# A change to a kernel

A Trainium2 kernel in raw Bass. Each change is traced through the code before it is run; then its result is given, and at the end why.

## The inputs

From the reference program:

~~~python
D_MODEL = 1024
BATCH = 1
SEQ = 256
DEPTH = 2
F32 = jnp.float32
EPS = 1e-6
MEM_LEN = 256
MAX_POS_OFFSET = 1024
SSM_WIDTH = 512
SSM_GROUP = 16
SSM_GROUPS = SSM_WIDTH // SSM_GROUP
SSM_STATE = 64
DT_MIN = 1e-3
DT_MAX = 1e-1
ATT_HEAD_DIM = 64
ATT_SLOTS = 4
DIL_PAIRS = ((128, 1), (512, 4), (2048, 16))
N_DIL = len(DIL_PAIRS)
ATT_HEADS = ATT_SLOTS * N_DIL
ATT_WIDTH = ATT_HEADS * ATT_HEAD_DIM
ATT_OUT = ATT_SLOTS * ATT_HEAD_DIM
BLOCK = 128
ROPE_THETA = 10000.0
X_HEADS = 4
X_HEAD_DIM = 128
X_WIDTH = X_HEADS * X_HEAD_DIM
N_BRANCH = 3
IN_COLS = SSM_WIDTH + 3 * ATT_WIDTH + X_WIDTH + N_BRANCH * D_MODEL
D_FF = 2816
N_EXPERTS = 8
TOP_K = 2
D_FF_EXPERT = 3584
N_DENSE = (DEPTH + 1) // 2
N_MOE = DEPTH // 2
kernel_name = 'hybrid_s5_dilated_memory_moe_block'
~~~

The reference program's inputs, by name, type and shape:

~~~text
x: float32 [1, 256, 1024]
mem: float32 [1, 256, 1024]
positions: int32 [1, 256]
norm_mix: float32 [2, 1024]
w_in: float32 [2, 1024, 6400]
ssm_a_re: float32 [2, 32, 64]
ssm_a_im: float32 [2, 32, 64]
ssm_log_dt: float32 [2, 32]
ssm_b_re: float32 [2, 32, 64, 16]
ssm_b_im: float32 [2, 32, 64, 16]
ssm_c_re: float32 [2, 32, 16, 64]
ssm_c_im: float32 [2, 32, 16, 64]
ssm_d: float32 [2, 512]
ssm_w_glu: float32 [2, 512, 1024]
w_ssm_out: float32 [2, 512, 1024]
att_q_norm: float32 [2, 64]
att_k_norm: float32 [2, 64]
w_att_out: float32 [2, 256, 1024]
norm_mem: float32 [2, 1024]
w_mem_kv: float32 [2, 1024, 1024]
mem_q_norm: float32 [2, 128]
mem_k_norm: float32 [2, 128]
w_mem_out: float32 [2, 512, 1024]
w_o: float32 [2, 1024, 1024]
norm_ffn: float32 [2, 1024]
ffn_w_gate: float32 [1, 1024, 2816]
ffn_w_up: float32 [1, 1024, 2816]
ffn_w_down: float32 [1, 2816, 1024]
moe_w_router: float32 [1, 1024, 8]
moe_w_gate: float32 [1, 8, 1024, 3584]
moe_w_up: float32 [1, 8, 1024, 3584]
moe_w_down: float32 [1, 8, 3584, 1024]
~~~

## The kernel

This version passes the check below. Parts that the changes do not touch are left out, as marked.

~~~python
import math
from contextlib import ExitStack
import numpy as np
import concourse.bass as bass
from concourse import mybir
F32 = mybir.dt.float32
F32R = mybir.dt.float32r
I32 = mybir.dt.int32
ALU = mybir.AluOpType
ACT = mybir.ActivationFunctionType
AX = mybir.AxisListType
P = 128
# ... lines 13 to 21 left out
def decoder_trunk(nc, x_in, mem_in, positions, norm_mix, w_in, a_re, a_im, log_dt, b_re, b_im,
# ... lines 23 to 28 left out
    C = SEQ // P
# ... lines 30 to 33 left out
    SSM = GROUPS * GCH
    KS = SSM // P
# ... lines 36 to 38 left out
    HD = g_q.shape[1]
    SLOTS = w_att_out.shape[1] // HD
    DIL = (1, 4, 16)
    SPAN = 128
    NG = len(DIL)
    HEADS = NG * SLOTS
    AW = HEADS * HD
    XD = g_mq.shape[1]
    XW = w_mem_kv.shape[2] // 2
    XH = XW // XD
    Q0, K0, V0, MQ0, GATE0 = SSM, SSM + AW, SSM + 2 * AW, SSM + 3 * AW, SSM + 3 * AW + XW
# ... lines 50 to 52 left out
    assert SEQ == MEM == 2 * P and 2 * STATE == P and L == 2 and HD == 64 and XD == P
# ... lines 54 to 68 left out
    def sem(name):
        if name not in sems:
            sems[name] = ctx.enter_context(nc.semaphore(name))
        return sems[name]
    def buffers(stack):
        return lambda name, shape, dt=F32: stack.enter_context(nc.sbuf_tensor(name, shape, dt))
    with ctx:
        sb = buffers(ctx)
        ps = ctx.enter_context(nc.psum_tensor("ps", [P, 8, BANK], F32))
# ... lines 78 to 98 left out
        before = sb("before", [P, P])
        ramp_i = sb("ramp_i", [P, SEQ], I32)
        ramp = sb("ramp", [P, SEQ])
        NPAR = 3 * L * KD + L * KS + 2 * L
# ... lines 103 to 105 left out
        dsk = par[:, 3 * L * KD:3 * L * KD + L * KS].rearrange("p (l q) -> p l q", l=L)
# ... lines 107 to 115 left out
        gqk = sb("gqk", [P, L, 2, HD])
        rope = sb("rope", [P, 2, C, HD // 2])
# ... lines 118 to 122 left out
        soT_hi = renamed("soT_hi", [P, KS, SEQ], F32R)
        mem_lo = renamed("mem_lo", [P, KD, MEM], F32R)
        uT = mb("uT", [P, KS, SEQ])
        soT_lo = renamed("soT_lo", [P, KS, SEQ], F32R)
        gT = mb("gT", [P, KS, SEQ])
# ... lines 128 to 130 left out
        gT_hi = renamed("gT_hi", [P, KS, SEQ], F32R)
        bT = mb("bT", [P, NJ // 4, 2, P])
        gT_lo = renamed("gT_lo", [P, KS, SEQ], F32R)
# ... lines 134 to 136 left out
        rgain = mb("rgain", [P, 2, 2, C, HD])
        spT = mb("spT", [P, 12, NJ])
        dt16 = mb("dt16", [NJ, 2])
        rqk = mb("rqk", [P, C, 2 * HEADS])
        rqk2 = mb("rqk2", [P, C, 2 * HEADS])
# ... lines 142 to 150 left out
        invf = eb("invf", [P, HD // 2])
        ang = eb("ang", [P, C, HD // 2])
        turns = eb("turns", [P, C, HD // 2])
        eb("hole", [P, BANK - (2 * C + 1) * HD // 2])
# ... lines 155 to 173 left out
        qkT = lb("qkT", [P, 2, HEADS // 2, SEQ])
        turned = renamed("turned", [P, 2, C, AW], F32)
# ... lines 176 to 240 left out
        oatt = z[:, :, Q0:Q0 + SLOTS * HD]
# ... lines 242 to 294 left out
        SSM_COLS = 6
# ... lines 296 to 298 left out
        ATT_UNITS = C * SLOTS
# ... lines 300 to 302 left out
        assert Q0 + AW <= 3 * BANK and Q0 + 2 * AW <= 4 * BANK and MQ0 + XW <= 7 * BANK
        FILL = [(t, i) for t in range(SSM_COLS + 1, IN_FULL - 1) for i in range(2)][1:]
# ... lines 305 to 314 left out
        assert (SSM_COLS + 1) * BANK >= GATE0 and len(FILL) == UNITS + 2
        BATCHES = (("h", KD // 2), ("ssm", 1), ("b", 2), ("b2", 2), ("c", 2), ("u", KS // 2), ("qk", HEADS // 2), ("mem_qk", XH),
# ... lines 317 to 346 left out
        def _(sp):
# ... lines 348 to 363 left out
            for g, n in ((ssm_d, L * KS), (g_mq, L), (g_mk, L)):
# ... lines 365 to 443 left out
        def _(pool):
            built = sem("pool_chain")
            n = [0]
            def chain(ins):
                n[0] += 1
                ins.then_inc(built, 1)
                pool.wait_ge(built, n[0])
# ... lines 451 to 510 left out
            for i in range(HD // 2):
                nc.gpsimd.memset(invf[:, i:i + 1], float(np.float32(10000.0) ** np.float32(-i / (HD // 2))))
# ... lines 513 to 528 left out
            for l in range(L):
                for qk, g in enumerate((g_q, g_k)):
                    pool.dma_start(gqk[:, l, qk, :], g[l:l + 1, :].to_broadcast([P, HD])).then_inc(params, 16)
# ... lines 532 to 536 left out
            for l in range(L):
# ... lines 538 to 543 left out
                for v in range(NV):
# ... lines 545 to 551 left out
                    if v == 3:
                        rsqrt_mean(flat(rqk2), flat(rqk), HD, (sem("qk_squared"), l + 1), sem("qk_rs"))
# ... lines 554 to 568 left out
        def _(pe):
# ... lines 570 to 634 left out
            def mixer(l):
# ... lines 636 to 670 left out
                part(n, 1, 2, inputs_split, KT)
                if l == 0:
                    for r in range(2):
                        batch([c_raws[0][:, r, q, :] for q in range(4)])
                def scan_inputs():
                    pe.wait_ge(sem("columns_used"), acc[0])
                    for q in range(0, KS, 2):
                        batch([z[:, c, (q + i) * P:(q + i + 1) * P] for i in range(2) for c in range(C)])
                in_halves = [(t, i) for t in range(1, SSM_COLS + 2) for i in range(2)]
                def in_half(k, between=None):
                    t, i = in_halves[k]
                    part(n_in + 2 * t, i, 2, inputs_split, KT, between=between)
                def step_of(t, shape):
                    return t.rearrange(shape, m=2)
                def direct_matrix():
                    pe.wait_ge(sem("mT_zero"), l + 1)
                    if l > 0:
                        pe.wait_ge(sem("bu_used"), NV * l + 1)
                    for j in range(NJ):
                        o = 32 * (j % 4)
                        for r in range(2):
                            last = nc.tensor.matmul(ps[o:o + 32, 6, j // 4 * 32:j // 4 * 32 + 32], b_bars[l][:, r, j, :],
                                                    cT[:, j, r, :], start=r == 0, stop=r == 1, skip_group_check=True)
                    last.then_inc(sem("direct_done"), 1)
                def rotated_input(v):
                    if v == l:
                        pe.wait_ge(sem("mT_ready"), l + 1)
                    if v > 0:
                        pe.wait_ge(sem("bu_used"), NV * l + v)
                    if v >= 2:
                        pe.wait_ge(sem("y_used"), KS * l + v - 1)
                    for r in range(2):
                        col = SEQ + r * HALF
                        for late in range(2):
                            for s, j in enumerate(visit_groups(v)):
                                o = 32 * s
                                u = step_of(uT[o:o + 32, j // 4, :], "p (k m) -> p m k")
                                if late:
                                    last = nc.tensor.matmul(ps[:, 4 + s, col + 1:col + HALF], bT2[o:o + 32, j // 4, r, :],
                                                            u[:, 1, 0:HALF - 1], start=False, stop=True,
                                                            skip_group_check=True)
                                else:
                                    last = nc.tensor.matmul(ps[:, 4 + s, col:col + HALF], bT[o:o + 32, j // 4, r, :],
                                                            u[:, 0, :], start=True, stop=False, skip_group_check=True)
                    last.then_inc(sem("bu_done"), 1)
                def direct_output(v):
                    if v < NV - 1:
                        pe.wait_ge(sem("bu_used"), NV * l + v + 2)
                    nc.tensor.matmul(step_of(ps[:, 6 + v % 2, 0:SEQ], "p (k m) -> p m k")[:, 1, :], mT[:, v, :],
                                     step_of(uT[:, v, :], "p (k m) -> p m k")[:, 1, :], start=True, stop=False,
                                     skip_group_check=True)
                def state_output(v):
                    direct_output(v)
                    if v == 0:
                        pe.wait_ge(sem("second_output_ready"), l + 1)
                    pe.wait_ge(sem("states_ready"), NV * l + v + 1)
                    for m, by in enumerate((cT, cT2)):
                        for r in range(2):
                            for s, j in enumerate(visit_groups(v)):
                                y = step_of(ps[32 * s:32 * s + 32, 6 + v % 2, 0:SEQ], "p (k m) -> p m k")[:, m, :]
                                last = nc.tensor.matmul(y, by[:, j, r, :], wv[v % 2][:, s, r, :], start=False,
                                                        stop=r == 1, skip_group_check=True)
                    last.then_inc(sem("y_done"), 1)
                in_half(0, scan_inputs)
                pe.wait_ge(sem("transposed_used"), tr[0])
                if l == 0:
                    direct_matrix()
                    in_half(1)
                    rotated_input(0)
                else:
                    rotated_input(0)
                    in_half(1)
                    direct_matrix()
                for k in range(2, 2 * SSM_COLS):
                    in_half(k)
                    if k in INPUT_AFTER[l]:
                        rotated_input(INPUT_AFTER[l].index(k) + 1)
                    if k in OUTPUT_AFTER[l]:
                        state_output(OUTPUT_AFTER[l].index(k))
# ... lines 750 to 760 stand in the diff
                def scores(u):
                    if u >= ATT_UNITS:
                        c, hd = (u - ATT_UNITS) // 2, (u - ATT_UNITS) % 2 * 2
                        for i in range(2):
                            last = nc.tensor.matmul(ps[:, 4, i * MEM:(i + 1) * MEM], qmT[:, hd + i, c * P:(c + 1) * P],
                                                    kmT[:, hd + i, :], start=True, stop=True)
                        return last
                    c, s = u // SLOTS, u % SLOTS
                    nk = (c + 1) * P
                    for g in range(NG):
                        hd = g * SLOTS + s
                        o = HD * (hd % 2)
                        bank, col = 4 + g * nk // BANK, g * nk % BANK
                        last = nc.tensor.matmul(ps[:, bank, col:col + nk], qkT[o:o + HD, 0, hd // 2, c * P:(c + 1) * P],
                                                qkT[o:o + HD, 1, hd // 2, 0:nk], start=True, stop=True)
                    return last
                def blocks_of(u):
                    return 4 if u >= ATT_UNITS else NG * (u // SLOTS + 1)
                def transpose_probs(u):
                    for b in range(blocks_of(u)):
                        nc.tensor.transpose(ps[:, 6 + b // 4, b % 4 * P:(b % 4 + 1) * P],
                                            pr[:, u % 2, b * P:(b + 1) * P], ident[:])
                def weigh_values(u):
                    nb = blocks_of(u)
                    for b in range(nb):
                        if u >= ATT_UNITS:
                            hd, kc = (u - ATT_UNITS) % 2 * 2 + b // 2, b % 2
                            o, v = 2 * P + b // 2 * XD, kv[:, kc, XW + hd * XD:XW + (hd + 1) * XD]
                            first, end = kc == 0, kc == 1
                        else:
                            c, s = u // SLOTS, u % SLOTS
                            g, kc = b // (c + 1), b % (c + 1)
                            o, vo = 2 * P, V0 + (g * SLOTS + s) * HD
                            v = z[:, kc, vo:vo + HD]
                            first, end = b == 0, b == nb - 1
                        last = nc.tensor.matmul(ps[:, 5, o:o + v.shape[1]], pT[:, b * P:(b + 1) * P], v,
                                                start=first, stop=end, skip_group_check=True)
                    return last
                def narrow_rows(c, weights=None):
                    pair, width = 2 * (acc[0] % 2), COLS - IN_FULL * BANK
                    if weights is None:
                        pe.wait_ge(sem("columns_used"), acc[0] - 1)
                        weights = split_weights(n_in + LAST_IN + 2, width, 1)
                    w_hi, w_lo = weights
                    for k in range(KD):
                        if c == 0 and k == KD // 2:
                            split_half(2)
                        t = slice(c * P, (c + 1) * P)
                        last = split_product(ps[:, pair + c, 0:width], inputs_split[0][:, k, t], inputs_split[1][:, k, t],
                                             w_hi[:, k, :], w_lo[:, k, :], k == 0, k == KD - 1)
                    if c == C - 1:
                        acc[0] += 1
                        last.then_inc(sem("columns_done"), 1)
                    return weights
                for s in range(UNITS + 2):
                    if s >= 1:
                        pe.wait_ge(sem("slot_used"), (UNITS + 2) * l + s)
                    if 1 <= s <= UNITS:
                        pe.wait_ge(sem("probs_ready"), UNITS * l + s)
                    if s >= 2:
                        pe.wait_ge(sem("probsT_ready"), UNITS * l + s - 1)
                    if 1 <= s <= UNITS:
                        transpose_probs(s - 1)
                    if s >= 2:
                        last = weigh_values(s - 2)
                    if s < UNITS:
                        last = scores(s)
                    last.then_inc(sem("slot_done"), 1)
                    if s < len(FILL):
                        t, i = FILL[s]
                        if t == "glu":
                            if i == 0:
                                pe.wait_ge(sem("glu_operand_ready"), l + 1)
                            part(n_in + GLU_TILE + i, 0, 1, gTs, KS)
                        elif t == "transposes":
                            pe.wait_ge(sem("glu_done"), l + 1)
                            pe.wait_ge(sem("columns_used"), acc[0] - 1)
                            pair = 2 * (acc[0] % 2)
                            for q in range(KS):
# ... lines 840 to 846 left out
                        elif t == "out":
                            pe.wait_ge(sem("columns_used"), COL_TILES * l + SOUT_COL)
                            part(n_in + OUT_TILE, 0, 1, soT, KS)
# ... lines 850 to 858 left out
                part(n + 1, 0, 1, soT, KS)
# ... lines 860 to 873 left out
                part(n + 3, 0, 1, omT, KS)
                part(n + 4, 0, 1, omT, KS, between=lambda: block_pairs(merged, 0, KT, (sem("merged_ready"), 2 * l + 1)))
# ... lines 876 to 1102 left out
        def _(act):
            emptied = [0]
            cols = [0]
            def from_batch(moves):
                act.wait_ge(sem("transposed"), emptied[0] + 1)
                for dst, src, scale in moves(ps[:, 4 + emptied[0] % 4, :]):
                    last = nc.scalar.activation(dst, src, ACT.Copy, scale=scale)
# ... lines 1110 to 1118 left out
            def weights_high(l, count=1):
                for _ in range(count):
# ... lines 1121 to 1127 left out
                    for o in TILE_HALVES:
                        nc.scalar.activation(hi_m[:, m % 2, o], ring[:, n % R, o], ACT.Copy).then_inc(
                            sem("mixer_hi_ready"), 1)
            def take_columns(dst):
                act.wait_ge(sem("columns_done"), cols[0] + 1)
                pair = 2 * (cols[0] % 2)
                for c in range(C):
                    last = nc.scalar.activation(dst[:, c, :], ps[:, pair + c, 0:dst.shape[2]], ACT.Copy,
                                                scale=rs[:, 2 + c:3 + c])
# ... lines 1137 to 1143 left out
            def state_steps(l):
# ... lines 1145 to 1147 left out
                nc.scalar.activation(s[:, 5, :], s[:, 9, :], ACT.Sin, scale=-1.0, bias=half_pi[0:NJ, :])
# ... lines 1149 to 1158 left out
            def tables(l):
                for piece, (j0, j1) in enumerate(TABLE_PIECES):
                    act.wait_ge(sem("phase_ready"), 2 * l + piece + 1)
                    nc.scalar.activation(table(sintab, j0, j1), table(sintab, j0, j1), ACT.Sin, scale=TWO_PI)
                    nc.scalar.activation(table(costab, j0, j1), table(costab, j0, j1), ACT.Sin, scale=-TWO_PI,
                                         bias=half_pi[:]).then_inc(sem("rotation_ready"), 1)
            def mixer(l):
                if l > 0:
                    act.wait_ge(sem("x_ready"), l)
                if l == 0:
                    act.wait_ge(sem("par_transposed"), 1)
                    nc.scalar.activation(par[:], ps[:, 0, 0:NPAR], ACT.Copy).then_inc(sem("par_ready"), 1)
                    act.wait_ge(sem("par_ready"), 1)
                    for q in range(0, KD, 2):
# ... lines 1173 to 1176 left out
                        for i in range(2):
                            last = nc.scalar.activation(xT_hi[:, q + i, :], b[:, i * SEQ:(i + 1) * SEQ], ACT.Copy,
                                                        scale=gains[:, 1, 0, q + i:q + i + 1])
# ... lines 1180 to 1182 left out
                    for q in range(0, KD, 2):
                        act.wait_ge(sem("memT_low"), q // 2 + 1)
                        nc.scalar.activation(memT[:, q:q + 2, :], ps[:, 4 + q // 2 % 4, :].rearrange(
                            "p (k t) -> p k t", k=2), ACT.Copy).then_inc(sem("transposed_used"), 1)
# ... lines 1187 to 1190 left out
                    sum_squares(2, x, "x_squared", z)
                    weights_high(l)
                def input_transposed():
                    for q in range(0, KD, 2):
                        act.wait_ge(sem("transposed"), emptied[0] + 1)
                        b = ps[:, 4 + emptied[0] % 4, :]
                        for i in range(2):
                            last = nc.scalar.activation(in_hi[:, q + i, :], b[:, i * SEQ:(i + 1) * SEQ], ACT.Copy,
                                                        scale=gains[:, 0, l, q + i:q + i + 1])
                        last.then_inc(sem("input_hi_ready"), 1)
                        emptied[0] += 1
                def take_memory(half):
                    act.wait_ge(sem("mem_rs"), 1)
                    act.wait_ge(sem("columns_done"), cols[0] + 1)
                    for c in range(C):
                        last = nc.scalar.activation(kv[:, c, half * BANK:(half + 1) * BANK],
                                                    ps[:, 2 * (cols[0] % 2) + c, :], ACT.Copy, scale=rs[:, c:c + 1])
                    cols[0] += 1
                    last.then_inc(sem("columns_used"), 1)
                if l > 0:
                    input_transposed()
                    weights_high(l)
                    take_memory(0)
                    weights_high(l)
                else:
                    state_steps(l)
                    act.wait_ge(sem("mem_loaded"), 16)
                    sum_squares(0, h, "mem_squared", z)
                    weights_high(l)
                    act.wait_ge(sem("mem_squared"), 1)
                    input_transposed()
                    take_memory(0)
                    act.wait_ge(sem("transposed_used"), batches_to(l, "h"))
                    from_batch(coefficients_moves)
                    weights_high(l)
                    act.wait_ge(sem("x_loaded"), 16)
                    sum_squares(2, x, "x_squared", z)
                weights_high(l)
                take_memory(1)
                if l > 0:
                    tables(l)
                weights_high(l)
                if l == 0:
                    for dst in (bT, bT2):
                        for r in range(2):
                            from_batch(lambda b: input_matrix_moves(dst, r, b))
                act.wait_ge(sem("x_rs"), 2 * l + 1)
                take_columns(z[:, :, 0:BANK])
                if l == 0:
                    act.wait_ge(sem("zeros_ready"), 1)
                    for r in range(2):
                        from_batch(lambda b: output_matrix_moves(r, b))
                for q in range(0, KS, 2):
                    from_batch(pairs(uT, q))
                weights_high(l)
                if l == 0:
                    weights_high(l)
                def take_direct():
                    act.wait_ge(sem("direct_done"), l + 1)
                    for g in range(4):
                        rows = slice(32 * g, 32 * g + 32)
                        last = nc.scalar.activation(mT[rows, :, rows], ps[rows, 6, 0:P].rearrange("p (q c) -> p q c", q=4),
                                                    ACT.Copy)
                    last.then_inc(sem("mT_ready"), 1)
                if l == 0:
                    take_direct()
                if l == 0:
                    act.wait_ge(sem("rope_angle_ready"), 1)
                    nc.scalar.activation(rope[:, 1], ang[:], ACT.Sin)
                    nc.scalar.activation(rope[:, 0], turns[:], ACT.Sin, scale=-1.0,
                                         bias=half_pi[:]).then_inc(sem("rope_ready"), 1)
                    weights_high(l)
                    tables(l)
                def head_squares(src, o, dim, heads, sums, scrap, rows=range(C)):
                    for c in rows:
                        for hd in range(heads):
                            last = nc.scalar.activation(scrap(c, hd), src[:, c, o + hd * dim:o + (hd + 1) * dim],
                                                        ACT.Square, accum_out=sums(c, hd))
                    return last
# ... lines 1270 to 1276 stand in the diff
                        n = k // 2
                        take_columns(z[:, :, n * BANK:(n + 1) * BANK])
                    if k == 2 and l > 0:
                        take_direct()
                    if k in (2, 4, 6):
                        act.wait_ge(sem("columns_used"), cols[0])
                    if k == 3:
                        head_squares(kv, 0, XD, XH, lambda c, hd: rm[:, 1, c, hd:hd + 1],
                                     lambda c, hd: xT_hi[:, XH + hd, c * XD:(c + 1) * XD]).then_inc(sem("mk_squared"), 1)
                    if k in (4, 5):
                        qk_squares(0, k - 4)
                    if k in (6, 7):
                        last = qk_squares(1, k - 6)
                        if k == 7:
                            last.then_inc(sem("qk_squared"), 1)
                    if k == 9:
                        act.wait_ge(sem("mk_rs"), l + 1)
                        for c in range(C):
                            for hd in range(XH):
                                kk = kv[:, c, hd * XD:(hd + 1) * XD]
                                last = nc.scalar.activation(kk, kk, ACT.Copy, scale=rm2[:, 1, c, hd:hd + 1])
                        last.then_inc(sem("mk_ready"), 1)
                act.wait_ge(sem("y_used"), KS * (l + 1))
                nc.scalar.activation(flat(gT), flat(gT), ACT.Gelu_apprx_tanh).then_inc(sem("gelu_ready"), 1)
                act.wait_ge(sem("gelu_ready"), l + 1)
                nc.scalar.activation(flat(gT_hi), flat(gT), ACT.Copy).then_inc(sem("gT_hi_ready"), 1)
                take_columns(z[:, :, SSM_COLS * BANK:(SSM_COLS + 1) * BANK])
                for i in range(0, HEADS // 2, 2):
                    from_batch(pairs(qkT[:, 0], i))
                for i in range(0, XH, 2):
                    from_batch(pairs(kmT, i, lambda k: gmq[:, l, 1:2]))
                weights_high(l)
                for i in range(0, HEADS // 2, 2):
                    from_batch(pairs(qkT[:, 1], i))
                for i in range(0, XH, 2):
                    from_batch(pairs(qmT, i, lambda k: gmq[:, l, 0:1]))
                head_squares(z, MQ0, XD, XH, lambda c, hd: rm[:, 0, c, hd:hd + 1],
                             lambda c, hd: cT[:, (c * XH + hd) * 2:(c * XH + hd + 1) * 2].rearrange(
                                 "p j r c -> p (j r c)")).then_inc(sem("mq_squared"), 1)
                weights_high(l)
                for s in range(UNITS + 2):
                    if 1 <= s <= UNITS:
                        w = (4 if s > ATT_UNITS else NG * ((s - 1) // SLOTS + 1)) * P
                        act.wait_ge(sem("slot_done"), (UNITS + 2) * l + s + 1)
                        nc.scalar.activation(pT[:, 0:w], flat_banks(6, 2)[:, 0:w], ACT.Copy).then_inc(
                            sem("probsT_ready"), 1)
                    if s < ATT_UNITS:
                        w = NG * (s // SLOTS + 1) * P
                        act.wait_ge(sem("max_ready"), UNITS * l + s + 1)
                        nc.scalar.activation(pr[:, s % 2, 0:w], sc[:, s % 2, 0:w], ACT.Exp, scale=-1.0,
                                             bias=stat[:, s, 0:1], accum_out=stat[:, s, 1:2]).then_inc(
                                                 sem("probs_ready"), 1)
                    elif s < UNITS:
                        c, hd = (s - ATT_UNITS) // 2, (s - ATT_UNITS) % 2 * 2
                        act.wait_ge(sem("max_ready"), UNITS * l + s + 1)
                        for i in range(2):
                            last = nc.scalar.activation(
                                pr[:, s % 2, i * MEM:(i + 1) * MEM], ps[:, 4, i * MEM:(i + 1) * MEM], ACT.Exp,
                                scale=scale_mq[:, c, hd + i:hd + i + 1], bias=rm[:, 0, c, hd + i:hd + i + 1],
                                accum_out=rm[:, 1, c, hd + i:hd + i + 1])
                        last.then_inc(sem("probs_ready"), 1)
                    if s < AHEAD - 1:
                        weights_high(l)
                    if s < len(FILL):
                        t, i = FILL[s]
                        if t == "glu":
                            if i == 0:
                                act.wait_ge(sem("columns_done"), cols[0] + 1)
                                act.wait_ge(sem("columns_used"), cols[0])
                                pair = 2 * (cols[0] % 2)
                                nc.scalar.activation(sig, ps[:, pair:pair + 2, :], ACT.Sigmoid).then_inc(
                                    sem("columns_used"), 1)
                            cols[0] += 1
                        elif t == "transposes":
                            act.wait_ge(sem("columns_done"), cols[0] + 1)
                            pair = 2 * (cols[0] % 2)
                            nc.scalar.activation(flat(soT_hi), flat_banks(pair, 2), ACT.Copy).then_inc(
                                sem("soT_hi_ready"), 1)
                            cols[0] += 1
# ... lines 1356 to 1368 left out
                def operand_high(dst, q):
                    act.wait_ge(sem("transposed"), emptied[0] + 1)
                    b = ps[:, 4 + emptied[0] % 4, :]
                    nc.scalar.activation(dst[:, q:q + 2, :], b.rearrange("p (k t) -> p k t", k=2),
                                         ACT.Copy).then_inc(sem("xT_hi_ready"), 1)
# ... lines 1374 to 1391 left out
            def hi_part(src, src_full, m, shift, after=True, up=None):
# ... lines 1393 to 1397 left out
                nc.scalar.activation(hi[:, m % H, :], src, ACT.Copy).then_inc(sem("hi_ready"), 1)
            def dense():
# ... lines 1400 to 1403 left out
                for half in range(2):
                    act.wait_ge(sem("columns_done"), COL_TILES - 1 + half)
                    split(half, 0, False, 1)
                    for q in range(half * KT, (half + 1) * KT, 2):
                        act.wait_ge(sem("transposed"), emptied[0] + 1)
                        b = ps[:, 4 + emptied[0] % 4, :]
                        for i in range(2):
                            last = nc.scalar.activation(hT_hi[:, q + i, :], b[:, i * SEQ:(i + 1) * SEQ], ACT.Copy,
                                                        scale=gains[:, 2, 0, q + i:q + i + 1])
# ... lines 1413 to 1417 left out
                def silu(gate_done, bank=0):
                    act.wait_ge(sem("split_used"), gate_done)
                    for c in range(C):
                        o = slice(c * 256, (c + 1) * 256)
                        last = nc.scalar.activation(gate_act[:, o], ps[:, bank + c, 0:256], ACT.Silu,
                                                    scale=rs[:, 2 + c:3 + c])
                    last.then_inc(sem("silu_done"), 1)
                def act_hi(f, dst=aT_hi, bank=2):
                    act.wait_ge(sem("actT_done"), f)
                    nc.scalar.activation(dst[:, 0:BANK], ps[:, bank, :], ACT.Copy).then_inc(sem("aT_hi_ready"), 1)
# ... lines 1428 to 1443 left out
                for k in range(KD):
                    last = nc.scalar.activation(xT_hi[:, k, :], memT[:, k, :], ACT.Copy, scale=gains[:, 1, 1, k:k + 1])
                last.then_inc(sem("memory_hi_ready"), 1)
                next_batches = [0]
                def from_next_batch(moves):
                    next_batches[0] += 1
                    act.wait_ge(sem("next_batch_done"), next_batches[0])
                    for dst, src, scale in moves(ps[:, 3, :]):
                        last = nc.scalar.activation(dst, src, ACT.Copy, scale=scale)
# ... lines 1453 to 1476 left out
            def experts():
# ... lines 1478 to 1490 left out
                for c in range(C):
                    last = nc.scalar.activation(h_hi[:, c, :], x[:, c, :], ACT.Copy, scale=rs[:, 2 + c:3 + c])
                last.then_inc(sem("h_hi_ready"), 1)
                act.wait_ge(sem("logits_ready"), 1)
                for c in range(C):
                    last = nc.scalar.activation(lg[:, c, :], lg[:, c, :], ACT.Exp, scale=rs[:, 2 + c:3 + c])
                last.then_inc(sem("routes_exp"), 1)
                split(2, 0)
                def gathered_high(pair, odd, half):
                    k = slice(half * KT, (half + 1) * KT)
                    act.wait_ge(sem("xe_scaled"), 2 * pair + 1 + half)
                    nc.scalar.activation(xe_hi[:, k], xe[:, k, odd * P:(odd + 1) * P], ACT.Copy).then_inc(
                        sem("xe_hi_ready"), 1)
                def expert(pair, odd, last_one):
# ... lines 1505 to 1512 left out
                    def act_hi(a, down_done, dst=aT_hi):
                        act.wait_ge(sem("actT_done"), a)
                        act.wait_ge(sem("split_used"), down_done)
                        nc.scalar.activation(dst[:, 0:BANK], ps[:, 2, :], ACT.Copy).then_inc(sem("aT_hi_ready"), 1)
# ... lines 1517 to 1538 left out
                    if last_one:
                        rest = slice(BANK, D)
                        act.wait_ge(sem("y_half_done"), e // NE + 1)
                        nc.scalar.activation(y_hi[:, 0:BANK], ps[:, 4, :], ACT.Copy).then_inc(sem("y_half_hi_ready"), 1)
                    act.wait_ge(sem("split_used"), M + s0 + MOE_TILES)
                    nc.scalar.activation(y_hi[:, rest], flat_banks(4, 2)[:, rest], ACT.Copy).then_inc(
# ... lines 1545 to 1569 left out
        def _(dve):
# ... lines 1571 to 1573 left out
            def chain(ins):
                n[0] += 1
                ins.then_inc(done, 1)
                dve.wait_ge(done, n[0])
# ... lines 1578 to 1737 left out
                state_rates(l)
                weights_low(l)
                state_coefficients(l)
                weights_low(l)
                input_low(l)
                weights_low(l)
                state_matrices(l)
                weights_low(l)
                table_turns()
                weights_low(l)
                rotary_angles()
                table_coarse(l)
                weights_low(l)
                table_fine()
                weights_low(l)
                table_folds()
            def ssm(l):
                weights_low(l)
                for v in range(NV):
                    if v < 2:
                        dve.wait_ge(sem("rotation_ready"), 2 * l + v + 1)
                    cos, sin = costab[:, 4 * v:4 * v + 4, :], sintab[:, 4 * v:4 * v + 4, :]
                    bu = ps[:, 4:8, SEQ:2 * SEQ].rearrange("p s (r t) -> p s r t", r=2)
                    dve.wait_ge(sem("bu_done"), NV * l + v + 1)
                    V.tensor_tensor(wa[:], bu, spread(cos, 2, 2), ALU.mult)
                    last = V.tensor_tensor(wb[:], bu, spread(sin, 2, 2), ALU.mult)
                    last.then_inc(sem("bu_used"), 1)
                    weights_low(l)
                    dve.wait_ge(sem("bu_used"), NV * l + v + 1)
                    w = wv[v % 2]
                    if v >= 2:
                        dve.wait_ge(sem("y_done"), NV * l + v - 1)
                    V.tensor_tensor(w[:, :, 0, :], wa[:, :, 0, :], wb[:, :, 1, :], ALU.add)
                    chain(V.tensor_tensor(w[:, :, 1, :], wa[:, :, 1, :], wb[:, :, 0, :], ALU.subtract))
                    if v > 0:
                        dve.wait_ge(sem("states_ready"), NV * l + v)
                    if l == 0 and v > 0:
                        skip_path(l, v - 1)
                    for s, j in enumerate(visit_groups(v)):
                        for r in range(2):
                            last = V.tensor_tensor_scan(wp[:, s, r, :], spT[:, 1, j:j + 1].to_broadcast([P, HALF]),
                                                        w[:, s, r, :], 0.0, ALU.mult, ALU.add)
                    n[0] += 1
                    last.then_inc(done, 1)
                    weights_low(l)
                    if l > 0 and v > 0:
                        skip_path(l, v - 1)
                    dve.wait_ge(done, n[0])
                    V.tensor_tensor(wc[:], wp[:], spread(cos, 2, 2), ALU.mult)
                    V.tensor_tensor(wp[:], wp[:], spread(sin, 2, 2), ALU.mult).then_inc(sem("states_turned"), 1)
                if l > 0:
                    weights_low(l)
            def skip_path(l, q):
                dve.wait_ge(sem("y_done"), NV * l + q + 1)
                if q == 0:
                    dve.wait_ge(params, 16 * 2 * L)
                V.scalar_tensor_tensor(out=gT[:, q, :], in0=uT[:, q, :], scalar=dsk[:, l, q:q + 1],
                                       in1=ps[:, 6 + q % 2, 0:SEQ], op0=ALU.mult,
                                       op1=ALU.add).then_inc(sem("y_used"), 1)
            def attention_inputs(l):
                dve.wait_ge(sem("rgain_ready"), l + 1)
                dve.wait_ge(sem("states_turned"), NV * (l + 1))
                a, b = turned[:, 0], turned[:, 1]
                a_, b_ = (t.rearrange("p c (h d) -> p c h d", d=HD) for t in (a, b))
                lo_, hi_ = slice(0, HD // 2), slice(HD // 2, HD)
                def rotate(i):
                    dve.wait_ge(sem("columns_used"), COL_TILES * l + 2 + (3, 4)[i])
                    own = z[:, :, Q0 + i * AW:Q0 + (i + 1) * AW]
                    for r, t in enumerate((a, b)):
                        for c in range(C):
                            last = V.tensor_tensor(t[:, c, :].rearrange("p (h d) -> p h d", d=HD),
                                                   own[:, c, :].rearrange("p (h d) -> p h d", d=HD),
                                                   spread(rgain[:, i, r, c, :], 1, HEADS), ALU.mult)
                    chain(last)
                    dve.wait_ge(sem("qk_squared"), l + 1)
                    by_head = own.rearrange("p c (h d) -> p c h d", d=HD)
                    V.tensor_tensor(by_head[:, :, :, lo_], a_[:, :, :, lo_], b_[:, :, :, hi_], ALU.subtract)
                    return V.tensor_tensor(by_head[:, :, :, hi_], b_[:, :, :, lo_], a_[:, :, :, hi_], ALU.add)
                def norm(i):
# ... lines 1817 to 1828 stand in the diff
                weights_low(l)
            def attention(l):
                def take(u):
                    if u >= ATT_UNITS:
                        c, hd = (u - ATT_UNITS) // 2, (u - ATT_UNITS) % 2 * 2
                        chain(V.reciprocal(rm2[:, 1, c, hd:hd + 2], rm[:, 1, c, hd:hd + 2]))
                        return V.tensor_tensor(omem[:, c, hd * XD:(hd + 2) * XD].rearrange("p (h d) -> p h d", d=XD),
                                               ps[:, 5, 2 * P:BANK].rearrange("p (h d) -> p h d", d=XD),
                                               spread(rm2[:, 1, c, hd:hd + 2], 2, XD), ALU.mult)
                    c, s = u // SLOTS, u % SLOTS
                    chain(V.reciprocal(stat[:, u, 2:3], stat[:, u, 1:2]))
                    return V.tensor_scalar(oatt[:, c, s * HD:(s + 1) * HD], ps[:, 5, 2 * P:2 * P + HD],
                                           stat[:, u, 2:3], None, ALU.mult)
                if l == 0:
                    dve.wait_ge(sem("mask_ready"), 1)
                for s in range(UNITS + 2):
                    if s == GLU_AT // 2:
                        dve.wait_ge(sem("mq_rs"), l + 1)
                    dve.wait_ge(sem("slot_done"), (UNITS + 2) * l + s + 1)
                    if s >= 2:
                        last = take(s - 2)
                    if s < ATT_UNITS:
                        c = s // SLOTS
                        w = NG * (c + 1) * P
                        if s >= 2:
                            dve.wait_ge(sem("probs_ready"), UNITS * l + s - 1)
                        last = V.scalar_tensor_tensor(
                            out=sc[:, s % 2, 0:w], in0=ps[:, 4:6, :].rearrange("p b n -> p (b n)")[:, 0:w],
                            scalar=-HD ** -0.5, in1=mask[:, c * NG * P:c * NG * P + w], op0=ALU.mult, op1=ALU.subtract)
                        last.then_inc(sem("slot_used"), 1)
                        dve.wait_ge(sem("slot_used"), (UNITS + 2) * l + s + 1)
                        V.tensor_reduce(stat[:, s, 0:1], sc[:, s % 2, 0:w], AX.X, ALU.min).then_inc(sem("max_ready"), 1)
                    elif s < UNITS:
                        c, hd = (s - ATT_UNITS) // 2, (s - ATT_UNITS) % 2 * 2
                        last = V.tensor_reduce(rm2[:, 0, c, hd:hd + 2], ps[:, 4, :].rearrange("p (h m) -> p h m", m=MEM),
                                               AX.X, ALU.max)
                        last.then_inc(sem("slot_used"), 1)
                        dve.wait_ge(sem("slot_used"), (UNITS + 2) * l + s + 1)
                        V.scalar_tensor_tensor(out=rm[:, 0, c, hd:hd + 2], in0=rm2[:, 0, c, hd:hd + 2], scalar=-1.0,
                                               in1=scale_mq[:, c, hd:hd + 2], op0=ALU.mult,
                                               op1=ALU.mult).then_inc(sem("max_ready"), 1)
                    else:
                        last.then_inc(sem("slot_used"), 1)
                    if s < AHEAD:
                        weights_low(l)
                    if s == GLU_AT // 2:
                        dve.wait_ge(sem("gT_hi_ready"), l + 1)
                        V.tensor_tensor(flat(gT_lo), flat(gT), flat(gT_hi).bitcast(F32), ALU.subtract).then_inc(
                            sem("glu_operand_ready"), 1)
                    if s == GLU_AT + 2:
                        dve.wait_ge(sem("columns_used"), COL_TILES * l + VALUE_COL - 1)
                        dve.wait_ge(sem("columns_done"), COL_TILES * l + VALUE_COL)
                        pair = 2 * ((VALUE_COL - 1) % 2)
                        V.tensor_tensor(sout, ps[:, pair:pair + 2, :], sig, ALU.mult).then_inc(sem("columns_used"), 1)
                        dve.wait_ge(sem("columns_used"), COL_TILES * l + VALUE_COL)
                        V.memset(stat[:, 0, 3:4], 0.0).then_inc(sem("glu_done"), 1)
                    if s >= 1 and FILL[s - 1][0] == "transposes":
                        dve.wait_ge(sem("soT_hi_ready"), l + 1)
                        pair = 2 * ((SOUT_COL - 1) % 2)
                        V.tensor_tensor(flat(soT_lo), ps[:, pair:pair + 2, :].rearrange("p b n -> p (b n)"),
                                        flat(soT_hi).bitcast(F32), ALU.subtract).then_inc(sem("columns_used"), 1)
            cols = [0]
            def gate_of(b, half):
                return z[:, :, GATE0 + b * D + half * BANK:GATE0 + b * D + (half + 1) * BANK]
            def gated(b, half):
                dve.wait_ge(sem("columns_done"), cols[0] + 1)
                pair = 2 * (cols[0] % 2)
                g = gate_of(b, half)
                dst = merged[:, :, half * BANK:(half + 1) * BANK] if b == 0 else g
                V.tensor_tensor(dst, ps[:, pair:pair + 2, :], g, ALU.mult).then_inc(sem("columns_used"), 1)
                cols[0] += 1
            def add_branch(b, half):
                o = slice(half * BANK, (half + 1) * BANK)
                dve.wait_ge(sem("columns_used"), cols[0])
                last = V.tensor_tensor(merged[:, :, o], merged[:, :, o], gate_of(b, half), ALU.add)
                if b == 2:
                    last.then_inc(sem("merged_ready"), 1)
                else:
                    chain(last)
# ... lines 1908 to 2211 left out
~~~

## The check

Each version is built for the chip and then run in the instruction-level simulator with its race detector on. The run must end, and the outputs must be finite and agree with the reference within bounds. A version can fail by a data race, a semaphore race, a deadlock, NaN or inf, wrong values, a read of memory that it has not written, or a refusal by the build. The simulator fills memory that was never written with NaN and refuses most reads of bytes that still belong to an earlier tile.

## Change 1, to the kernel above

~~~diff
--- before.py
+++ after.py
@@ -750,11 +750,11 @@
                 def head_blocks(src, o, count, wait):
                     for i in range(0, count, 2):
                         batch([src[:, c, o + (i + d) * P:o + (i + d + 1) * P] for d in range(2) for c in range(C)], wait)
-                head_blocks(z, Q0, HEADS // 2, (sem("qk_ready"), 2 * l + 1))
+                head_blocks(z, Q0, HEADS // 2, (sem("queries_ready"), l + 1))
                 head_blocks(kv, 0, XH, (sem("mk_ready"), l + 1))
                 all_columns = acc[0]
                 def keys_and_memory_queries():
-                    head_blocks(z, Q0 + AW, HEADS // 2, (sem("qk_ready"), 2 * l + 2))
+                    head_blocks(z, Q0 + AW, HEADS // 2, (sem("keys_ready"), l + 1))
                     head_blocks(z, MQ0, XH, (sem("columns_used"), all_columns))
                 in_half(2 * SSM_COLS, keys_and_memory_queries)
                 pe.wait_ge(sem("transposed_used"), tr[0])
@@ -1270,7 +1270,17 @@
                 def qk_squares(i, c):
                     return head_squares(z, Q0 + i * AW, HD, HEADS, lambda c, hd: rqk[:, c, i * HEADS + hd:i * HEADS + hd + 1],
                                         lambda c, hd: xT_hi[:, 3 * c + hd // 4, hd % 4 * HD:(hd % 4 + 1) * HD], (c,))
+                def norm_queries():
+                    act.wait_ge(sem("queries_turned"), l + 1)
+                    act.wait_ge(sem("qk_rs"), l + 1)
+                    for c in range(C):
+                        for hd in range(HEADS):
+                            own = z[:, c, Q0 + hd * HD:Q0 + (hd + 1) * HD]
+                            last = nc.scalar.activation(own, own, ACT.Copy, scale=rqk2[:, c, hd:hd + 1])
+                    last.then_inc(sem("queries_ready"), 1)
                 for k in range(1, 2 * SSM_COLS):
+                    if k == 2 * SSM_COLS - 1:
+                        norm_queries()
                     if l > 0 or k > 2:
                         weights_high(l)
                     if k % 2 == 0:
@@ -1817,12 +1827,12 @@
                     by_head = z[:, :, Q0 + i * AW:Q0 + (i + 1) * AW].rearrange("p c (h d) -> p c h d", d=HD)
                     dve.wait_ge(sem("qk_rs"), l + 1)
                     V.tensor_tensor(by_head, by_head, spread(rqk2[:, :, i * HEADS:(i + 1) * HEADS], 3, HD),
-                                    ALU.mult).then_inc(sem("qk_ready"), 1)
-                chain(rotate(0))
+                                    ALU.mult).then_inc(sem("keys_ready"), 1)
+                rotate(0).then_inc(sem("queries_turned"), 1)
                 if l > 0:
                     weights_low(l)
                 skip_path(l, NV - 1)
-                norm(0)
+                dve.wait_ge(sem("queries_turned"), l + 1)
                 chain(rotate(1))
                 weights_low(l)
                 norm(1)
~~~

### Trace

1. The diff, hunk by hunk.
 - PE, `head_blocks(z, Q0, ...)`: the wait changes from `qk_ready` at 2l+1 to `queries_ready` at l+1.
 - PE, the key blocks: the wait changes from `qk_ready` at 2l+2 to `keys_ready` at l+1.
 - ACT: a new `norm_queries` runs at k = 2·6-1 = 11, ahead of that trip's `weights_high`. It waits on `queries_turned` and `qk_rs`, then scales the query columns of `z` in place by `rqk2`.
 - DVE: `norm` now increments `keys_ready`. `chain(rotate(0))` becomes an increment of `queries_turned`, `norm(0)` goes, and a wait on `queries_turned` stands before `rotate(1)`.
 - SBUF touched: `z` and `rqk2`. No PSUM bank and no shape changes.

2. Semaphore values. Per layer `queries_turned` gets one increment (end of `rotate(0)`), `queries_ready` one (the last of C·HEADS = 24 activations), and `keys_ready` one (`norm(1)`, the only remaining printed call). The waits are l+1: 1, then 2. Each name has one incrementing engine, so no other increment can meet these waits. Whether an omitted line still waits on `qk_ready` cannot be seen; both printed waits are renamed.

3. DVE neighbours. `rotate(0)` reads `a_` and `b_` out of `turned`, and `rotate(1)` overwrites `turned`. Did the removed `chain` leave that open? No: `dve.wait_ge(sem("queries_turned"), l + 1)` stands directly before `chain(rotate(1))`. The increment is on the second combining op, and the Trainium skill (PSUM page) gives VectorE a strict FIFO queue, so the first op is behind it too. `n[0]` and `done` lose their increment together with its count. `skip_path(l, NV - 1)` between them touches `gT`, `uT`, `dsk` and PSUM bank 7, not `turned`.

4. The waits that left with `norm(0)`: one `qk_rs` wait on DVE. `rotate(1)` writes the same `turned` bytes that `rotate(0)` wrote without that wait, and the key columns, whose ACT readers end with `qk_squared`, awaited inside `rotate`. `norm(1)` waits on `qk_rs` itself and follows `chain(rotate(1))`. Nothing printed leaned on the removed wait.

5. New ACT operands. `own` is a [P, 64] fp32 SBUF slice; the scale is `rqk2[:, c, hd:hd + 1]`, a [P, 1] fp32 SBUF operand. ACTIVATE takes per-partition pointer scales, and bias stays absent. With hd from 0 to 11, the columns are 0..11 of 24, the same half that `norm(0)` spread over d. Each head is multiplied by the same factor, so the values agree. In-place input and output have the same address, shape and dtype.

6. Order of `z` accesses. DVE's query writes reach ACT through `queries_turned`; ACT's writes reach PE through `queries_ready`, on the last of an in-order stream. DVE meanwhile rewrites key columns Q0+768 onward, while ACT touches Q0..Q0+767: disjoint. Later `oatt` writes at Q0..Q0+255 come from `take`, after `slot_done`, which PE raises after its query transposes. That closes the write-after-read.

7. Order of `rqk2`. Pool writes it in `rsqrt_mean(..., (sem("qk_squared"), l + 1), sem("qk_rs"))`, and ACT waits on `qk_rs`. In layer 1 Pool overwrites it only after `qk_squared` reaches 2, raised by an ACT instruction queued after layer 0's `norm_queries`. Closed.

8. Deadlock is the serious question: ACT now stops at k = 11 before a `weights_high`. Can DVE reach the end of `rotate(0)` without that tile? Count tiles. PE's `in_half(k)` uses tile `n_in + 2 * t + i`. For layer 1 the printed ACT calls before the loop are six (after `sum_squares`, after `input_transposed`, after `take_memory(0)`, before `take_memory(1)`, after it, after `uT`), then one per k. With two more in lines left out, k = 10 gives the 18th. With four memory tiles and two for t = 0, tile indices 0..17 reach `in_half(11)`. This covers `take_columns` at k = 10, which needs t = 5, that is `in_half(8)` and `in_half(9)`.

9. Layer 0 skips k = 1 and 2. Seven calls are printed before the loop; `take_columns` at k = 2 needs tiles 0..7, hence eight, so at least one call must lie in omitted lines; three do. Again 18 stand before k = 11.

10. DVE low halves. Layer 0: the printed preparation has seven `weights_low` calls, and `ssm` has 1 + 4·2 = 9 with NV = 4 (the visit per KS group, as `skip_path` and `y_used` imply). With two more in lines left out, that gives 18 before `rotate(0)`, which need high tiles 0..17: exactly those ACT has given. Two more follow in `attention_inputs`, 20 in all. Cross-check: ACT has 19 through k = 11, two more before the slots and AHEAD-1 in them; DVE has 20 plus AHEAD. Both come to 20 + AHEAD. Layer 1 then should have 17 before `rotate(0)` and three in `attention_inputs`. The fit is exact, though omitted preparation lines keep it from being a full proof.

11. Does `rotate(0)` need a later PE half through `states_turned`? `INPUT_AFTER` and `OUTPUT_AFTER` are left out, but the passing order bounds them. In layer 0, v = 3 waits for `bu_done` with 16 lows made, so PE is at most past `in_half(9)`. `skip_path(0, 2)` comes with 17 lows, at most `in_half(10)`. In layer 1 `skip_path(1, 2)` comes with 16 lows, tiles 0..15; that is at most `in_half(9)`. All lie before `in_half(12)`, the first half that ACT now holds back.

12. Remaining waits of `rotate(0)`: `columns_used` at COL_TILES·l+5 covers two memory tiles and t = 0, 1, 2, taken by k = 4; `qk_squared` comes at k = 7. `rgain_ready` is raised in lines left out, but DVE already had to pass it. Layer 1's 16th low sits after `rotate(0)`, and ACT's k = 10 columns need it, so there `queries_turned` is already on the way.

13. `qk_rs`: Pool needs `qk_squared` and its v = 3 place. Those visits are fed by DVE's `states_turned`, available by step 11. Pool's own code around it is left out; no printed dependency leads back to ACT's k = 11.

14. After release, `skip_path(l, NV - 1)` has only 18 lows in either layer, so `state_output(3)` must follow `in_half(11)` at the latest. It does not need ACT's k = 11 either. ACT's Gelu wait on `y_used` comes later and is met by DVE. PE requests query blocks only after its loop, so it holds nothing that ACT needs first.

15. Weighing. No race, illegal operand or changed value was found. The riskiest new access is ACT's in-place rewrite of the queries, closed by `act.wait_ge(sem("queries_turned"), l + 1)` before it and the `queries_ready` wait on PE after it. The remaining doubt is a cycle at k = 11 through omitted Pool lines, against which the counts of steps 8 to 11 speak. The forecast is a pass.

Verdict before the run: it passes the check (chance of passing: 86 in 100).

### Result

The version failed with a data race.

~~~text
PsumBankConflict: PSUM bank conflict (core 0): PE WRITE(ps) and the earlier DVE READ(ps) both use PSUM bank 7, partitions 0-31, and nothing orders them: the earlier instruction is DVE instruction #230 and engine PE is only synchronized with DVE instructions through #229.
Prior Instruction I-15934 : DVE TensorScalarPtr wait:S[y_done]>=4 out=[dt.float32@gT_set+768:[[1024, 128], [1, 256]]] in=[dt.float32@uT_set+768:[[1024, 128], [1, 256]], dt.float32@par_set+51:[[60, 128], [1, 1]], dt.float32@ps_set+3584:[[4096, 128], [1, 256]]] op0=AluOpType.mult reverse0=False op1=AluOpType.add reverse1=False apply_transpose=False is_tensor_scalar_addr=False is_scalar_tensor_tensor=True is_tensor_tensor_scan=False negate_second_output=False  update:S[y_used]++1
Current Instruction I-2041 :  PE Matmult wait:S[transposed_used]>=16 out=[dt.float32@ps_set+3584:[[4096, 128], [1, 128]]] in=[dt.float32@ident_set:[[128, 128], [1, 128]], dt.float32@z_set+1024:[[12800, 128], [1, 128]]] start_tensor_calc=True stop_tensor_calc=True is_transpose=True tile_size=(128, 128) tile_position=(0, 0) 
~~~

## Trying a fix

The earlier DVE instruction, #230, waits `y_done` >= 4 and reads ps+3584 = 7·512, bank 7, into gT+768 = 3·256: `skip_path(0, 3)`. The PE write comes from z+1024 = Q0+4·128, the third query batch (i = 4). DVE #229 ends `rotate(0)`. In the original, `norm(0)` followed `skip_path`, so its `qk_ready` also freed bank 7. Now `rotate(0).then_inc(sem("queries_turned"), 1)` precedes `skip_path`; ACT passes that on as `queries_ready`, so PE may transpose while DVE still reads. The `transposed_used` >= 16 wait adds no order after #230. PE needs the last `y_used`, KS·(l+1), before its query blocks. Waiting there covers both layers and the later batches in PE's queue, and leaves ACT free to scale queries during `skip_path`.

~~~diff
--- before.py
+++ after.py
@@ -751,4 +751,5 @@
                     for i in range(0, count, 2):
                         batch([src[:, c, o + (i + d) * P:o + (i + d + 1) * P] for d in range(2) for c in range(C)], wait)
+                pe.wait_ge(sem("y_used"), KS * (l + 1))
                 head_blocks(z, Q0, HEADS // 2, (sem("queries_ready"), l + 1))
                 head_blocks(kv, 0, XH, (sem("mk_ready"), l + 1))
~~~

`skip_path` increments `y_used` KS times per layer, the last time on the reported read, so the wait orders that read before the transposes. It should add no cycle: PE has issued `state_output(3)` in its loop by then, and the original `norm(0)` wait imposed the same order. The next layer's increments need later PE work, so the count is stable. What remains is a left-out user of `qk_ready` or another order that `norm(0)` carried. Chance of passing: 86 in 100.

The patched version passed the check.

The pass bears out the added order in both layers; the patched version was not run on a chip. The patch cures the fault and leaves the scaling of the queries on ACT. It is somewhat wide: the first two query batches, in layer 0 in banks 5 and 6 by the cycle of `from_batch`, also wait for the last `skip_path`, so that overlap is given up. A wait before the third batch, or `y_used` awaited in `norm_queries`, would also order the reported read; no run tested either. Whether a query batch falls in bank 7 in layer 1 depends on left-out lines, so a wait before the third batch is not shown to be enough there.

## Why change 1 failed

A semaphore orders a consumer after what the incrementing engine had completed by then, not after that engine's later instructions.

The PSUM page of the Trainium skill settles the chip: a TensorE write and a VectorE read in the same bank and quadrant at once raise `PSUM_COLLISION` and can return wrong data. Whether they would overlap in time on a chip was not tried.

The trace in hindsight. Step 3 holds for `turned` but stopped short. It named the exact access, "touches `gT`, `uT`, `dsk` and PSUM bank 7, not `turned`", and then compared it only with `turned`. It never asked who writes bank 7 next.

Step 4 counted the waits that left with `norm(0)` and concluded "Nothing printed leaned on the removed wait". The loss was an ordering signal, not a wait. Step 1's "No PSUM bank" hid the same point, since the query transposes that PE issues under the new wait write `ps` banks.

Step 6 followed only `z` through `queries_turned` and `queries_ready`. Step 14 noticed that `skip_path` comes after the release but used it only for deadlock. Step 15 then named ACT's in-place rewrite of the queries as the riskiest new access, and its forecast of a pass was false.

The printed code was enough. ACT's `from_batch` shows batches in `ps[:, 4 + emptied[0] % 4, :]`, so three query batches in a row can reach bank 7. The deadlock counts of steps 8 to 10 agree between the two engines when recounted.

To carry over. When a signal that a consumer awaits moves to an earlier instruction or another engine, list every access the old signal also covered through queue order, PSUM bank reads included. For each that conflicts with what the consumer reads or writes next, check that some other wait still orders it.
